# Overlapping the mean-square matmuls with the first attention projections, and the last head's attention tail with the first merge projections on TensorE

A Trainium2 kernel in raw Bass, reviewed for correctness before it was run.

## The reference

~~~python
import math
import jax, jax.numpy as jnp
from jax import lax
import numpy as np
D_MODEL = 1024
BATCH = 1
SEQ = 256
DEPTH = 1
MOBA_HEADS = 8
MOBA_HEAD_DIM = 128
MOBA_WIDTH = MOBA_HEADS * MOBA_HEAD_DIM
MOBA_BLOCK = 256
MOBA_TOPK = 3
MOBA_QUERY_CHUNK = 64
DN_HEADS = 8
DN_KEY_DIM = 128
DN_VALUE_DIM = 128
DN_QK = DN_HEADS * DN_KEY_DIM
DN_V = DN_HEADS * DN_VALUE_DIM
DN_CONV = 4
DN_CHUNK = 64
IN_SIZES = (MOBA_WIDTH, MOBA_WIDTH, MOBA_WIDTH, DN_QK, DN_QK, DN_V, DN_V, DN_HEADS, DN_HEADS, D_MODEL, D_MODEL)
IN_WIDTH = sum(IN_SIZES)
N_EXPERTS = 64
N_GROUPS = 8
TOPK_GROUPS = 4
TOP_K = 8
EXPERT_DIM = 256
SHARED_DIM = 256
ROUTED_SCALE = 2.5
DISPATCH_BLOCK = 128
LN_EPS = 1e-5
RMS_EPS = 1e-6
L2_EPS = 1e-6
DEEPNORM_ALPHA = (2 * DEPTH) ** 0.25
DEEPNORM_BETA = (8 * DEPTH) ** -0.25
kernel_name = "moba_gdn_gated_merge_moe_deepnorm"
def layer_norm(x, g, b):
    xf = x.astype(jnp.float32)
    mu = jnp.mean(xf, axis=-1, keepdims=True)
    xc = xf - mu
    var = jnp.mean(xc * xc, axis=-1, keepdims=True)
    y = xc * lax.rsqrt(var + LN_EPS) * g.astype(jnp.float32) + b.astype(jnp.float32)
    return y.astype(x.dtype)
def l2norm(x):
    return x * lax.rsqrt(jnp.sum(x * x, axis=-1, keepdims=True) + L2_EPS)
def moba_attention(q, k, v):
    B, S, H, Dh = q.shape
    BLK, CQ = MOBA_BLOCK, MOBA_QUERY_CHUNK
    Sp = -(-S // BLK) * BLK
    if Sp != S:
        pad = ((0, 0), (0, Sp - S), (0, 0), (0, 0))
        q, k, v = jnp.pad(q, pad), jnp.pad(k, pad), jnp.pad(v, pad)
    NB = Sp // BLK
    NC = Sp // CQ
    qh = q.transpose(0, 2, 1, 3)
    kb = k.transpose(0, 2, 1, 3).reshape(B, H, NB, BLK, Dh)
    vb = v.transpose(0, 2, 1, 3).reshape(B, H, NB, BLK, Dh)
    kmean = jnp.mean(kb.astype(jnp.float32), axis=3)
    gate = jnp.einsum('bhsd,bhnd->bhsn', qh.astype(jnp.float32), kmean)
    qblk = jnp.arange(Sp) // BLK
    past = jnp.arange(NB)[None, :] < qblk[:, None]
    gate = jnp.where(past, gate, -jnp.inf)
    nsel = min(MOBA_TOPK, NB)
    _, sel = lax.top_k(gate, nsel)
    valid = sel < qblk[None, None, :, None]
    def chunks(t):
        return t.reshape(B, H, NC, CQ, t.shape[-1]).transpose(0, 2, 1, 3, 4).reshape(B * NC, H, CQ, t.shape[-1])
    q_c, sel_c, valid_c = chunks(qh), chunks(sel), chunks(valid)
    b_id = jnp.repeat(jnp.arange(B, dtype=jnp.int32), NC)
    c_id = jnp.tile(jnp.arange(NC, dtype=jnp.int32), B)
    scale = Dh ** -0.5
    key_off = jnp.arange(BLK)
    q_off = jnp.arange(CQ)
    h_ix = jnp.arange(H)[:, None, None]
    def attend(args):
        qc, sc, vc, b, c = args
        kbb, vbb = kb[b], vb[b]
        ksel = kbb[h_ix, sc]
        vsel = vbb[h_ix, sc]
        j = (c * CQ) // BLK
        kown, vown = kbb[:, j], vbb[:, j]
        s_sel = jnp.einsum('hqd,hqnkd->hqnk', qc, ksel, preferred_element_type=jnp.float32) * scale
        s_sel = jnp.where(vc[..., None], s_sel, -jnp.inf).reshape(H, CQ, nsel * BLK)
        s_own = jnp.einsum('hqd,hkd->hqk', qc, kown, preferred_element_type=jnp.float32) * scale
        causal = (j * BLK + key_off)[None, :] <= (c * CQ + q_off)[:, None]
        s_own = jnp.where(causal[None], s_own, -jnp.inf)
        p = jax.nn.softmax(jnp.concatenate([s_sel, s_own], axis=-1), axis=-1)
        p_sel = p[..., :nsel * BLK].reshape(H, CQ, nsel, BLK).astype(vsel.dtype)
        p_own = p[..., nsel * BLK:].astype(vown.dtype)
        return (jnp.einsum('hqnk,hqnkd->hqd', p_sel, vsel)
                + jnp.einsum('hqk,hkd->hqd', p_own, vown))
    out = lax.map(attend, (q_c, sel_c, valid_c, b_id, c_id))
    out = out.reshape(B, NC, H, CQ, Dh).transpose(0, 1, 3, 2, 4).reshape(B, Sp, H, Dh)
    return out[:, :S]
def causal_depthwise_conv(x, w):
    width, channels = w.shape
    return lax.conv_general_dilated(
        x, w[:, None, :].astype(x.dtype), window_strides=(1,), padding=[(width - 1, 0)],
        dimension_numbers=("NWC", "WIO", "NWC"), feature_group_count=channels)
def chunk_gated_delta_rule(q, k, v, g, beta):
    B, S, H, Dk = q.shape
    Dv = v.shape[-1]
    C = DN_CHUNK
    N = S // C
    def chunks(t):
        return t.reshape(B, N, C, H, t.shape[-1]).transpose(0, 3, 1, 2, 4)
    q, k, v = chunks(q), chunks(k), chunks(v)
    gc = jnp.cumsum(g.reshape(B, N, C, H).transpose(0, 3, 1, 2), axis=-1)
    bt = beta.reshape(B, N, C, H).transpose(0, 3, 1, 2)[..., None]
    kb, vb = k * bt, v * bt
    incl = jnp.tril(jnp.ones((C, C), dtype=bool))
    strict = jnp.tril(jnp.ones((C, C), dtype=bool), -1)
    diff = gc[..., :, None] - gc[..., None, :]
    decay = jnp.where(incl, jnp.exp(jnp.where(incl, diff, 0.0)), 0.0)
    L = jnp.where(strict, jnp.einsum('bhnid,bhnjd->bhnij', kb, k) * decay, 0.0)
    eye = jnp.eye(C, dtype=jnp.float32)
    T = lax.linalg.triangular_solve(L + eye, jnp.broadcast_to(eye, L.shape), left_side=True,
                                    lower=True, unit_diagonal=True)
    u = T @ vb
    w = T @ (kb * jnp.exp(gc)[..., None])
    A = jnp.einsum('bhnid,bhnjd->bhnij', q, k) * decay
    qd = q * jnp.exp(gc)[..., None]
    kd = k * jnp.exp(gc[..., -1:] - gc)[..., None]
    glast = jnp.exp(gc[..., -1])
    xs = (jnp.moveaxis(qd, 2, 0), jnp.moveaxis(kd, 2, 0), jnp.moveaxis(u, 2, 0),
          jnp.moveaxis(w, 2, 0), jnp.moveaxis(A, 2, 0), jnp.moveaxis(glast, 2, 0))
    def step(state, inp):
        qd_i, kd_i, u_i, w_i, a_i, gl_i = inp
        v_new = u_i - jnp.einsum('bhcd,bhde->bhce', w_i, state)
        o = jnp.einsum('bhcd,bhde->bhce', qd_i, state) + jnp.einsum('bhcj,bhje->bhce', a_i, v_new)
        state = state * gl_i[..., None, None] + jnp.einsum('bhcd,bhce->bhde', kd_i, v_new)
        return state, o
    state0 = jnp.zeros((B, H, Dk, Dv), jnp.float32)
    _, o = lax.scan(step, state0, xs)
    return o.transpose(1, 0, 3, 2, 4).reshape(B, S, H, Dv)
def gated_delta_net(q, k, v, z, a, b, conv_w, a_log, dt_bias, norm_w):
    Bsz, S, _ = q.shape
    qkv = jax.nn.silu(causal_depthwise_conv(jnp.concatenate([q, k, v], axis=-1), conv_w))
    qc, kc, vc = jnp.split(qkv, [DN_QK, 2 * DN_QK], axis=-1)
    qf = l2norm(qc.reshape(Bsz, S, DN_HEADS, DN_KEY_DIM).astype(jnp.float32)) * (DN_KEY_DIM ** -0.5)
    kf = l2norm(kc.reshape(Bsz, S, DN_HEADS, DN_KEY_DIM).astype(jnp.float32))
    vf = vc.reshape(Bsz, S, DN_HEADS, DN_VALUE_DIM).astype(jnp.float32)
    beta = jax.nn.sigmoid(b.astype(jnp.float32))
    g = -jnp.exp(a_log.astype(jnp.float32)) * jax.nn.softplus(a.astype(jnp.float32) + dt_bias.astype(jnp.float32))
    o = chunk_gated_delta_rule(qf, kf, vf, g, beta)
    zf = z.reshape(Bsz, S, DN_HEADS, DN_VALUE_DIM).astype(jnp.float32)
    o = o * lax.rsqrt(jnp.mean(o * o, axis=-1, keepdims=True) + RMS_EPS) * norm_w.astype(jnp.float32) * jax.nn.silu(zf)
    return o.reshape(Bsz, S, DN_V).astype(q.dtype)
def token_mixer(x, w_in, conv_w, a_log, dt_bias, norm_w, w_branch_a, w_branch_b, w_out):
    Bsz, S, _ = x.shape
    proj = x @ w_in
    (q_a, k_a, v_a, q_b, k_b, v_b, z_b, a_b, b_b, gate_a, gate_b) = jnp.split(
        proj, np.cumsum(IN_SIZES)[:-1].tolist(), axis=-1)
    heads_a = lambda t: t.reshape(Bsz, S, MOBA_HEADS, MOBA_HEAD_DIM)
    y_a = moba_attention(heads_a(q_a), heads_a(k_a), heads_a(v_a)).reshape(Bsz, S, MOBA_WIDTH)
    y_b = gated_delta_net(q_b, k_b, v_b, z_b, a_b, b_b, conv_w, a_log, dt_bias, norm_w)
    merged = jax.nn.sigmoid(gate_a) * (y_a @ w_branch_a) + jax.nn.sigmoid(gate_b) * (y_b @ w_branch_b)
    return merged @ w_out
def swiglu(x, w_gate, w_up, w_down):
    return (jax.nn.silu(x @ w_gate) * (x @ w_up)) @ w_down
def moe_ffn(x, w_router, router_bias, w_gate_e, w_up_e, w_down_e, w_gate_s, w_up_s, w_down_s):
    Bsz, S, D = x.shape
    xf = x.reshape(-1, D)
    N = xf.shape[0]
    scores = jax.nn.sigmoid(jnp.dot(xf, w_router, preferred_element_type=jnp.float32))
    choice = scores + router_bias.astype(jnp.float32)
    grouped = choice.reshape(N, N_GROUPS, N_EXPERTS // N_GROUPS)
    group_score = jnp.sum(lax.top_k(grouped, 2)[0], axis=-1)
    _, gidx = lax.top_k(group_score, TOPK_GROUPS)
    gmask = jnp.any(gidx[..., None] == jnp.arange(N_GROUPS), axis=1)
    emask = jnp.repeat(gmask, N_EXPERTS // N_GROUPS, axis=1)
    _, eidx = lax.top_k(jnp.where(emask, choice, -jnp.inf), TOP_K)
    wts = jnp.take_along_axis(scores, eidx, axis=1)
    wts = wts / jnp.sum(wts, axis=-1, keepdims=True) * ROUTED_SCALE
    NK = N * TOP_K
    BLK = DISPATCH_BLOCK
    nb = -(-(NK + N_EXPERTS * (BLK - 1)) // BLK)
    P = nb * BLK
    flat_e = eidx.reshape(-1)
    flat_tok = jnp.arange(NK, dtype=jnp.int32) // TOP_K
    flat_w = wts.reshape(-1)
    order = jnp.argsort(flat_e)
    e_sorted = flat_e[order]
    counts = jnp.bincount(flat_e, length=N_EXPERTS)
    padded = (counts + BLK - 1) // BLK * BLK
    start = jnp.cumsum(counts) - counts
    pend = jnp.cumsum(padded)
    pstart = pend - padded
    dest = pstart[e_sorted] + (jnp.arange(NK) - start[e_sorted])
    tok_pad = jnp.full((P,), N, jnp.int32).at[dest].set(flat_tok[order])
    w_pad = jnp.zeros((P,), jnp.float32).at[dest].set(flat_w[order])
    blk_e = jnp.clip(jnp.searchsorted(pend, jnp.arange(nb) * BLK, side='right'), 0, N_EXPERTS - 1)
    x_ext = jnp.concatenate([xf, jnp.zeros((1, D), xf.dtype)], axis=0)
    def expert_block(acc, inp):
        tok, wt, e = inp
        xb = x_ext[tok]
        yb = swiglu(xb, w_gate_e[e], w_up_e[e], w_down_e[e]) * wt[:, None].astype(xb.dtype)
        return acc.at[tok].add(yb), None
    acc, _ = lax.scan(expert_block, jnp.zeros((N + 1, D), x.dtype),
                      (tok_pad.reshape(nb, BLK), w_pad.reshape(nb, BLK), blk_e))
    out = acc[:N] + swiglu(xf, w_gate_s, w_up_s, w_down_s)
    return out.reshape(Bsz, S, D)
def setup_inputs(seed: int = 0) -> dict:
    key = jax.random.key(seed)
    ks = jax.random.split(key, 24)
    def nrm(k, shape, scale):
        return jax.random.normal(k, shape, jnp.float32) * scale
    dt = jnp.exp(jax.random.uniform(ks[4], (DEPTH, DN_HEADS), jnp.float32, math.log(1e-3), math.log(1e-1)))
    return {
        "x": nrm(ks[0], (BATCH, SEQ, D_MODEL), 1.0),
        "w_in": nrm(ks[1], (DEPTH, D_MODEL, IN_WIDTH), D_MODEL ** -0.5),
        "dn_conv_w": nrm(ks[2], (DEPTH, DN_CONV, 2 * DN_QK + DN_V), DN_CONV ** -0.5),
        "dn_a_log": jnp.log(jax.random.uniform(ks[3], (DEPTH, DN_HEADS), jnp.float32, 1.0, 16.0)),
        "dn_dt_bias": jnp.log(jnp.expm1(dt)),
        "dn_norm_w": 1.0 + nrm(ks[5], (DEPTH, DN_VALUE_DIM), 0.02),
        "w_branch_a": nrm(ks[6], (DEPTH, MOBA_WIDTH, D_MODEL), MOBA_WIDTH ** -0.5),
        "w_branch_b": nrm(ks[7], (DEPTH, DN_V, D_MODEL), DN_V ** -0.5),
        "w_out": nrm(ks[8], (DEPTH, D_MODEL, D_MODEL), D_MODEL ** -0.5 * DEEPNORM_BETA),
        "ln1_g": 1.0 + nrm(ks[9], (DEPTH, D_MODEL), 0.02),
        "ln1_b": nrm(ks[10], (DEPTH, D_MODEL), 0.02),
        "w_router": nrm(ks[11], (DEPTH, D_MODEL, N_EXPERTS), D_MODEL ** -0.5),
        "router_bias": nrm(ks[12], (DEPTH, N_EXPERTS), 0.01),
        "w_gate_e": nrm(ks[13], (DEPTH, N_EXPERTS, D_MODEL, EXPERT_DIM), D_MODEL ** -0.5),
        "w_up_e": nrm(ks[14], (DEPTH, N_EXPERTS, D_MODEL, EXPERT_DIM), D_MODEL ** -0.5),
        "w_down_e": nrm(ks[15], (DEPTH, N_EXPERTS, EXPERT_DIM, D_MODEL), EXPERT_DIM ** -0.5 * DEEPNORM_BETA),
        "w_gate_s": nrm(ks[16], (DEPTH, D_MODEL, SHARED_DIM), D_MODEL ** -0.5),
        "w_up_s": nrm(ks[17], (DEPTH, D_MODEL, SHARED_DIM), D_MODEL ** -0.5),
        "w_down_s": nrm(ks[18], (DEPTH, SHARED_DIM, D_MODEL), SHARED_DIM ** -0.5 * DEEPNORM_BETA),
        "ln2_g": 1.0 + nrm(ks[19], (DEPTH, D_MODEL), 0.02),
        "ln2_b": nrm(ks[20], (DEPTH, D_MODEL), 0.02),
    }
def reference(x, w_in, dn_conv_w, dn_a_log, dn_dt_bias, dn_norm_w, w_branch_a, w_branch_b, w_out,
              ln1_g, ln1_b, w_router, router_bias, w_gate_e, w_up_e, w_down_e,
              w_gate_s, w_up_s, w_down_s, ln2_g, ln2_b):
    for l in range(DEPTH):
        mix = token_mixer(x, w_in[l], dn_conv_w[l], dn_a_log[l], dn_dt_bias[l], dn_norm_w[l],
                          w_branch_a[l], w_branch_b[l], w_out[l])
        x = layer_norm(DEEPNORM_ALPHA * x + mix, ln1_g[l], ln1_b[l])
        ffn = moe_ffn(x, w_router[l], router_bias[l], w_gate_e[l], w_up_e[l], w_down_e[l],
                      w_gate_s[l], w_up_s[l], w_down_s[l])
        x = layer_norm(DEEPNORM_ALPHA * x + ffn, ln2_g[l], ln2_b[l])
    return x
_drawn_inputs = setup_inputs
def setup_inputs(seed=0):
    import zlib
    import numpy as np
    out = dict(_drawn_inputs(seed))
    spreads = {}
    factors = {'dn_norm_w': 2.895, 'ln2_g': 2.837, 'ln2_b': 2.949}
    for name, (base, spread) in spreads.items():
        noise = np.random.default_rng([zlib.crc32(name.encode()), seed]).standard_normal(out[name].shape)
        drawn = base * np.exp(spread * noise) if base else spread * noise
        out[name] = __import__('jax').numpy.asarray(drawn.astype(out[name].dtype))
    for name, factor in factors.items():
        out[name] = (out[name] * factor).astype(out[name].dtype)
    return out
~~~

## The kernel before

This version passed the check below.

Parts that the change does not touch are left out, as marked.

~~~python
from contextlib import ExitStack
import numpy as np
import concourse.bass as bass
from concourse import mybir
F32 = mybir.dt.float32
F32R = mybir.dt.float32r
I32 = mybir.dt.int32
BF16 = mybir.dt.bfloat16
ALU = mybir.AluOpType
ACT = mybir.ActivationFunctionType
AX = mybir.AxisListType
P = 128
D = 1024
T = 256
TT = T // P
KC = D // P
H = 8
DH = 128
NE = 64
FE = 256
GROUPS = 8
TOP_G = 4
SLOTS = 64
LEVELS = 7
ALPHA = 2 ** 0.25
LN_EPS = 1e-5
RMS_EPS = 1e-6
L2_EPS = 1e-6
ROUTED_SCALE = 2.5
QK_SCALE = DH ** -0.5
NEG = -1e30
COL = {}
# ... lines 33 to 37 left out
CONST = {}
# ... lines 39 to 43 left out
NCONST = _at
# ... lines 45 to 65 left out
class Steps:
# ... lines 67 to 72 left out
    def settle(self):
        value = self.count
        if self.trip is not None:
            value = self.trip[0] * self.trip[1] + self.count
        self.engine.wait_ge(self.semaphore, value)
# ... lines 78 to 92 left out
def build(nc, ctx, x, w_in, dn_conv_w, dn_a_log, dn_dt_bias, dn_norm_w, w_branch_a, w_branch_b, w_out, ln1_g, ln1_b,
          w_router, router_bias, w_gate_e, w_up_e, w_down_e, w_gate_s, w_up_s, w_down_s, ln2_g, ln2_b, table, out):
    def sem(name):
        return ctx.enter_context(nc.semaphore(name))
    place = {}
    def at(name, shape, offset, dtype=F32):
        t = nc.alloc_sbuf_tensor_at(name, shape, dtype, offset=offset)
        place[name] = offset + -(-int(np.prod(shape[1:])) * (2 if dtype == BF16 else 4) // 32) * 32
        return t
    SLOT = 2048
    RING = 16512
    MIXW = RING + 12 * SLOT * 4
    REST = MIXW + 32768
# ... lines 106 to 121 left out
    TEMP = place["vb"]
# ... lines 123 to 138 left out
    SMALL = max(place["v_act"], place["gtmp"])
    conv_w = at("conv_w", [P, 96], SMALL)
    abT = at("abT", [16, T], place["w_ab"])
    szhi = at("szhi", [P, H, T], place["x_nat"], F32R)
    szlo = at("szlo", [P, H, T], place["kd0"], F32R)
    yalo = at("yalo", [P, H, T], RING + 11 * SLOT * 4, F32R)
    ab = at("ab", [P, TT, 16], place["conv_w"])
# ... lines 146 to 165 left out
    END = place["moment"]
    assert END <= nc.sbuf_usable_end, (END, nc.sbuf_usable_end)
    L = at("L", [P, TT, H, P], RING + 6 * SLOT * 4)
    AT = at("AT", [P, TT, H, P], place["L"])
    LM = at("LM", [P, TT, H, P], place["AT"])
    W = at("W", [P, TT, H, P], place["LM"])
    U = at("U", [P, TT, H, P], place["W"])
    TI = at("TI", [P, TT, H, P], place["U"])
    kq = at("kq", [P, H, 2 * T], place["AT"])
    R = at("R", [P, H, DH], place["AT"])
    osq = at("osq", [P, H, T], place["AT"])
    oT = at("oT", [P, H, T], place["LM"])
    V = at("V", [P, TT, H, DH], place["U"])
# ... lines 179 to 185 left out
    def c(name, n=None):
        a = const[:, CONST[name][0]:CONST[name][1]]
        return a if n is None else a.rearrange("p (n c) -> p n c", n=n)
    ident, levels = c("ident"), c("levels", LEVELS)
    four = [P, 4, P]
    eye = ident.unsqueeze(1).to_broadcast(four)
    bank = [ctx.enter_context(nc.psum_tensor(f"bank{i}", [P, 512], F32)) for i in range(8)]
    x_in, early_in, late_in, vec_in, ln1_in = sem("x_in"), sem("early_in"), sem("late_in"), sem("vec_in"), sem("ln1_in")
    mix_in = [[sem(f"mix_in{b}{k}") for k in range(4)] for b in range(2)]
    const_set = sem("const_set")
    x_turned, xT_vec, xhi_set, xlo_set = sem("x_turned"), sem("xT_vec"), sem("xhi_set"), sem("xlo_set")
    whi_set, wlo_set = sem("whi_set"), [sem("wlo_even_set"), sem("wlo_odd_set")]
# ... lines 198 to 206 left out
    inv_mm, inv_act, inv_vec = sem("inv_mm"), sem("inv_act"), sem("inv_vec")
    scan_mm, scan_act, scan_vec = sem("scan_mm"), sem("scan_act"), sem("scan_vec")
    rms_act, rms_vec, rms_mm = sem("rms_act"), sem("rms_vec"), sem("rms_mm")
    score_done, att_vec = sem("score_done"), sem("att_vec")
    vT_turned, p_turned, pv_done = sem("vT_turned"), sem("p_turned"), sem("pv_done")
    qk_set, vT_set, exp_set, ga_set = sem("qk_set"), sem("vT_set"), sem("exp_set"), sem("ga_set")
    v_set, probT_set, yahi_set, yalo_set = sem("v_set"), sem("probT_set"), sem("yahi_set"), sem("yalo_set")
    szhi_set, szlo_set = sem("szhi_set"), sem("szlo_set")
    gb_set, mer_vec, mhi_set, mlo_set = sem("gb_set"), sem("mer_vec"), sem("mhi_set"), sem("mlo_set")
    ln_act, ln_vec = sem("ln_act"), sem("ln_vec")
# ... lines 217 to 237 left out
    PAIRS, BATCH = NE // 2, 4
# ... lines 239 to 279 left out
    def tile_of(phase, h, k):
# ... lines 281 to 288 left out
        if k == 1:
            before = 0 if isinstance(h, int) and h == 0 else h - 1
            return wo_v[:, bass.ds(before, 1), :].rearrange("p a (k c) -> p (a k) c", k=KC)
        return (wb_v if k == 2 else wa_v)[:, :, bass.ds(h * P, P)]
    GATE_G, GATE_WIDE, GATE_CUM, GATE_ALL = 5, 6, 11, 14
    DIST_BANKS, SCAN_MM, LN_STATS, LN_TILE = 18, 12, 5, 7
    ROUT_SEL, ROUT_MOST = 32, 43
    PASSES = T // SLOTS
    block = ctx.enter_context(nc.Block())
    @block.sync
    def _(sp):
        first = CONST["levels"][0]
        sp.dma_start(x_nat[:], x[0].rearrange("(t p) d -> p t d", p=P)).then_inc(x_in, 16)
        sp.dma_start(const[:, 0:first], table[:, 0:first]).then_inc(early_in, 16)
        sp.dma_start(w_ab[:], w_in_v[:, :, COL["ab"]:COL["ab"] + 16]).then_inc(early_in, 16)
        sp.dma_start(conv_rows[:], dn_conv_w[0].rearrange("j (c p) -> (j c) p", p=P)).then_inc(early_in, 16)
# ... lines 305 to 315 left out
        load(0, 0, 0)
        sp.dma_start(const[:, first:], table[:, first:]).then_inc(late_in, 16)
        load(0, 0, 1)
        def load_expert(pair, b, parts):
# ... lines 320 to 373 left out
    def _(pe):
# ... lines 375 to 395 left out
        last.then_inc(ab_done, 1)
        pe.wait_ge(const_set, 6)
        pe.wait_ge(gate_vec, GATE_G)
        flat_g = decay_g[:].rearrange("p t h -> p (t h)")
        mm(bank[7][:, 0:16], c("tri"), flat_g, start=True, stop=True)
        mm(bank[7][:, 16:32], ones[:], flat_g, start=True, stop=True).then_inc(cum_done, 1)
        pe.wait_ge(xT_vec, 5)
        pe.wait_ge(gate_vec, GATE_WIDE)
        for n in range(TT * H):
            last = mm(bank[3 + n // 4][:, (n % 4) * P:(n % 4 + 1) * P], g_wide[:, n], c("tri"), start=True, stop=True)
            if n % 4 == 3:
                last.then_inc(wide_done, 1)
        def split_in(phase, i, b, k):
            pe.wait_ge(wlo_set[k % 2], i * 4 + (16 * phase + 2 * b + k // 2 + 1))
        def three(dst, left, right, start, stop):
            hi, lo = 0, 1
            for n, (l, r) in enumerate(((hi, hi), (hi, lo), (lo, hi))):
                last = mm(dst, left[l], right[r], start=start and n == 0, stop=stop and n == 2,
                          skip_group_check=True)
            return last
        def project(phase, i, b, k, dst, rhs=(xhi, xlo)):
            split_in(phase, i, b, k)
            for kc in range(KC):
                last = three(dst[:, 0:T], (whi[:, k, kc], wlo[:, k, kc]), (rhs[0][:, kc, :], rhs[1][:, kc, :]),
                             kc == 0, kc == KC - 1)
            last.then_inc(proj_done, 1)
        pe.wait_ge(xlo_set, 4)
        with pe.Fori(0, H // 2) as i:
            for b in range(2):
                h = i * 2 + b
                for n in range(3):
                    pe.wait_ge(conv_step, h * 12 + 4 * (n + 1))
                    project(0, i, b, n, bank[n])
                pe.wait_ge(dist_done, DIST_BANKS)
                pe.wait_ge(act_done, h * 4 + 5)
                pe.wait_ge(vb_done, h * 2 + 2)
                for t in range(TT):
                    last = tr(bank[6][:, t * P:(t + 1) * P], v_act[:, t * P:(t + 1) * P], ident)
                last.then_inc(v_turned, 1)
                project(0, i, b, 3, bank[3])
        def square_sums(i, b):
            h = i * 2 + b
            pe.wait_ge(sq_done, h + 1)
            pe.wait_ge(norm_act, h * 2 + 2)
            mm(bank[b][:], ones[:], sq[:, b], start=True, stop=True).then_inc(sumsq_done, 1)
        def key_products(i, b):
            h = i * 2 + b
            pe.wait_ge(norm_set, h + 3)
            pe.wait_ge(pair_set, h * 6 + 6)
            pe.wait_ge(kd_set, h + 1)
            for t in range(TT):
                both = kn[:, b].rearrange("p (a t c) -> p a t c", a=2, t=TT)[:, :, t, :]
                mm(bank[2 + b][:, t * 2 * P:(t + 1) * 2 * P], kn[:, b, t * P:(t + 1) * P], both,
                   start=True, stop=True)
            tr(bank[4 + b][:, 0:P], kn[:, b, 0:P], ident).then_inc(pair_done, 1)
        for b in range(2):
            square_sums(0, b)
        with pe.Fori(0, H // 2 - 1) as i:
            key_products(i, 0)
            for b in range(2):
                square_sums(i + 1, b)
            key_products(i, 1)
        for b in range(2):
            key_products(H // 2 - 1, b)
        def group(t, g, q):
            return t[:, g // 2, 4 * (g % 2) + q]
        for g in range(4):
            pe.wait_ge(masked, g + 1)
            for q in range(4):
                last = tr(bank[g][:, q * P:(q + 1) * P], group(LM, g, q), ident)
            last.then_inc(lm_turned, 1)
        def grow(j, last_one=False):
            for g in range(4):
                pe.wait_ge(masked, j * 4 + (5 + g))
                pe.wait_ge(inv_vec, j * 4 + (1 + g))
                pe.wait_ge(inv_act, j * 8 + (5 + g))
                for q in range(4):
                    last = mm(bank[g][:, q * P:(q + 1) * P], group(LM, g, q), group(U, g, q), start=True, stop=True)
                last.then_inc(inv_mm, 1)
            for g in range(4):
                pe.wait_ge(inv_act, j * 8 + (9 + g))
                pe.wait_ge(ti_set, g + 1)
                for q in range(4):
                    last = mm(bank[4 + g][:, q * P:(q + 1) * P], group(TI, g, q), group(W, g, q),
                              start=True, stop=True)
                last.then_inc(inv_mm, 1)
            for g in range(4):
                pe.wait_ge(inv_vec, j * 4 + (5 + g))
                if not last_one:
                    for q in range(4):
                        last = tr(bank[g][:, q * P:(q + 1) * P], group(U, g, q), ident)
                    last.then_inc(inv_mm, 1)
        with pe.Fori(0, LEVELS - 2) as j:
            grow(j)
        grow(LEVELS - 2, last_one=True)
        def heads(f, dst, n):
            for q in range(4):
                last = f(4 * n + q, dst[:, q * P:(q + 1) * P])
            last.then_inc(scan_mm, 1)
        pe.wait_ge(inv_act, 8 * LEVELS - 4)
        pe.wait_ge(vb_done, 2 + 2 * H)
        for n in range(2):
            heads(lambda h, o: mm(o, U[:, 0, h], vb[:, 0, h], start=True, stop=True), bank[n], n)
        pe.wait_ge(kd_set, 2 + H)
        for n in range(2):
            pe.wait_ge(scan_act, n + 1)
            heads(lambda h, o: mm(o, kd0[:, h], V[:, 0, h], start=True, stop=True), bank[2 + n], n)
        for n in range(2):
            heads(lambda h, o: mm(o, V[:, 0, h], AT[:, 0, h], start=True, stop=True), bank[4 + n], n)
        for n in range(2):
            pe.wait_ge(scan_act, n + 3)
            heads(lambda h, o: mm(o, kT1[:, h], S1[:, h], start=True, stop=True), bank[6 + n], n)
        for n in range(2):
            pe.wait_ge(scan_vec, 2 + 4 * (n + 1))
            heads(lambda h, o: mm(o, U[:, 1, h], R[:, h], start=True, stop=True), bank[n], n)
        def second_out(h, o):
            mm(o, S1[:, h], qd1[:, h], start=True, stop=False)
            return mm(o, V[:, 1, h], AT[:, 1, h], start=False, stop=True)
        for n in range(2):
            pe.wait_ge(scan_act, n + 5)
            heads(second_out, bank[2 + n], n)
        for n in range(4):
            pe.wait_ge(rms_act, n + 1)
            pe.wait_ge(scan_vec, 10 if n >= 2 else 2)
            mm(bank[4 + n][:], ones[:], osq[:, 2 * n:2 * n + 2].rearrange("p a t -> p (a t)"),
               start=True, stop=True).then_inc(rms_mm, 1)
        def prob_turn(h):
            pe.wait_ge(att_vec, h * 9 + 7)
            for n in range(3):
                last = tr(bank[5][:, n * P:(n + 1) * P], prob[:, n], ident)
            last.then_inc(p_turned, 1)
        def prob_value(h):
            pe.wait_ge(probT_set, h + 1)
            pe.wait_ge(v_set, h + 1)
            if not (isinstance(h, int) and h == 0):
                pe.wait_ge(yalo_set, h)
            mm(bank[6][:, 0:P], v_nat[:, 0], probT[:, 0], start=True, stop=True)
            mm(bank[6][:, P:T], v_nat[:, 0], probT[:, 1], start=True, stop=False)
            mm(bank[6][:, P:T], v_nat[:, 1], probT[:, 2], start=False, stop=True).then_inc(pv_done, 1)
        def attend(i, b, first=False):
            h = i * 2 + b
            if not first:
                pe.wait_ge(qk_set, h * 2)
            project(1, i, b, 0, bank[0])
            if not first:
                prob_turn(h - 1)
            project(1, i, b, 1, bank[1])
            if not first:
                pe.wait_ge(vT_set, h)
            project(1, i, b, 2, bank[2])
            if not first:
                prob_value(h - 1)
            pe.wait_ge(qk_set, h * 2 + 2)
            if not first:
                pe.wait_ge(att_vec, h * 9 - 8)
            mm(bank[4][:, 0:P], qkT[:, 0, 0:P], qkT[:, 1, 0:P], start=True, stop=True)
            mm(bank[4][:, P:3 * P], qkT[:, 0, P:T], qkT[:, 1, :], start=True, stop=True).then_inc(score_done, 1)
            if not first:
                pe.wait_ge(ga_set, h)
            project(1, i, b, 3, bank[3])
            pe.wait_ge(vT_set, h + 1)
            for t in range(TT):
                last = tr(bank[7][:, t * P:(t + 1) * P], vT[:, t * P:(t + 1) * P], ident)
            last.then_inc(vT_turned, 1)
        pe.wait_ge(scan_vec, 12)
        pe.wait_ge(rms_act, 8)
        attend(0, 0, first=True)
        attend(0, 1)
        with pe.Fori(1, H // 2) as i:
            for b in range(2):
                attend(i, b)
        prob_turn(H - 1)
        prob_value(H - 1)
        def project_out(b, last_one=False):
            wide = [w[:, 1].rearrange("p k c -> p (k c)") for w in (whi, wlo)]
            for t in range(TT):
                for s in range(2):
                    last = three(bank[4 + 2 * t + s][:], [m[:, b, t * P:(t + 1) * P] for m in (mhi, mlo)],
                                 [w[:, s * 512:(s + 1) * 512] for w in wide], False, False)
                if last_one:
                    last.then_inc(mixed, 1)
            if not last_one:
                last.then_inc(proj_done, 1)
        def merge(i, b, first=False):
            h = i * 2 + b
            if not first:
                pe.wait_ge(gb_set, h)
            project(2, i, b, 0, bank[0])
            split_in(2, i, b, 1)
            if first:
                for n in range(4):
                    last = mm(bank[4 + n][:], zeros[:, 0:P], zeros[:], start=True, stop=False, skip_group_check=True)
                last.then_inc(proj_done, 1)
            else:
                pe.wait_ge(mlo_set, h)
                project_out(1 - b)
                pe.wait_ge(mer_vec, h * 5)
            project(2, i, b, 2, bank[1], rhs=(szhi, szlo))
            project(2, i, b, 3, bank[2], rhs=(yahi, yalo))
        pe.wait_ge(vT_set, H)
        pe.wait_ge(yalo_set, H)
        pe.wait_ge(v_set, H)
        pe.wait_ge(probT_set, H)
        pe.wait_ge(szlo_set, 4)
        pe.wait_ge(const_set, 7)
        merge(0, 0, first=True)
        merge(0, 1)
        with pe.Fori(1, H // 2) as i:
            for b in range(2):
                merge(i, b)
        pe.wait_ge(wlo_set[1], 2 * 3 * H + 1)
        pe.wait_ge(mlo_set, H)
        project_out(1, last_one=True)
        for t in range(TT):
            pe.wait_ge(ln_vec, LN_TILE * (t + 1))
            for m in range(2):
                for n in range(4):
                    k = 4 * m + n
                    last = tr(bank[2 * t + m][:, n * P:(n + 1) * P], x_nat[:, t, k * P:(k + 1) * P], ident)
                last.then_inc(x1_turned, 1)
            pe.wait_ge(rout_in, 32)
            pe.wait_ge(x1T_act, 2 + t)
            if t == 1:
                pe.wait_ge(x1T_vec, 1)
            for k in range(KC):
                last = mm(bank[4 + 2 * t][0:NE, 0:P], w_rout[:, k], x1T[:, k, t * P:(t + 1) * P],
                          start=(k == 0), stop=(k == KC - 1))
            last.then_inc(log_done, 1)
        for t in range(TT):
            pe.wait_ge(logT_set, t + 1)
            tr(bank[5 + 2 * t][:, 0:NE], logT[:, t * P:(t + 1) * P], ident[0:NE, 0:NE]).then_inc(log_turned, 1)
        def shared(n, dst, f, tokens, chunks=range(KC)):
            for k in chunks:
                last = mm(dst, w_gu_s[:, n, k, f * P:(f + 1) * P], x1T[:, k, tokens],
                          start=(k == 0), stop=(k == KC - 1))
            return last
        pe.wait_ge(shared_in[0], 16)
        shared(0, bank[3][:, 0:T], 0, slice(0, T))
        pe.wait_ge(sco_set, TT)
        for n in range(4):
            last = mm(bank[4 + n][:], zeros[:, 0:P], zeros[:], start=True, stop=False, skip_group_check=True)
        last.then_inc(opened, 1)
        shared(0, bank[3][:, T:2 * T], 1, slice(0, T), range(4))
        pe.wait_ge(rout_step, ROUT_SEL)
        mm(bank[2][:, 0:NE], c("before"), selm[:, 0], start=True, stop=True)
        mm(bank[2][:, NE:2 * NE], c("before"), selm[:, 1], start=True, stop=False)
        mm(bank[2][:, NE:2 * NE], ones[:], selm[:, 0], start=False, stop=True)
        mm(bank[2][:, 2 * NE:3 * NE], ones[:], selm[:, 0], start=True, stop=False)
        mm(bank[2][:, 2 * NE:3 * NE], ones[:], selm[:, 1], start=False, stop=True).then_inc(pos_done, 1)
        shared(0, bank[3][:, T:2 * T], 1, slice(0, T), range(4, KC)).then_inc(sh_done, 1)
        def shared_down(t, n):
            for f in range(2):
                mm(bank[4 + 2 * t + n][:], hsT[:, f, t * P:(t + 1) * P], w_d_s[:, f, n * 512:(n + 1) * 512],
                   start=False, stop=False, skip_group_check=True)
        def gather(step, into=bank[3]):
            for c2 in range(2):
                k = 2 * step + c2
                for n in range(4):
                    last = mm(into[:, c2 * 256:(c2 + 1) * 256], x1r[:, n // 2, n % 2, k], pick[:, n // 2],
                              start=(n == 0), stop=(n == 3))
            last.then_inc(gath_done, 1)
        def scatter(b, part):
            for n in part:
                t, s, half = n // 4, n // 2 % 2, n % 2
                last = mm(bank[4 + 2 * t + s][:], drop[:, b, t * P:(t + 1) * P], yr[:, half, s * 512:(s + 1) * 512],
                          start=False, stop=False, skip_group_check=True)
            return last
        def pair_step(q, i, m, shared_too=False):
            b, n = m % 2, i * 2 + m // 2
            j = q * PAIRS + (i * 4 + m)
            slot = 6 * b
            for a in range(2):
                for w in range(2):
                    pe.wait_ge(exp_in[slot + 3 * a + w], q * 256 + i * 32 + (m // 2) * 16 + 16)
            pe.wait_ge(xg_set, q * 68 + n * 4 + 4)
            pe.wait_ge(hid_set, j + 1)
            tokens = xg[m // 2][:, b]
            for k in range(KC):
                for a in range(2):
                    last = mm(bank[0][64 * a:64 * a + 64, :], tokens[:, k, 64 * a:64 * a + 64],
                              ring[:, slot + 3 * a:slot + 3 * a + 2, k * FE:(k + 1) * FE],
                              start=(k == 0), stop=(k == KC - 1))
            last.then_inc(gu_done, 1)
            pe.wait_ge(pick_set, q * 72 + n * 4 + 6)
            pe.wait_ge(hidT_set, j + 1)
            gather(2 * b)
            pe.wait_ge(ylo_set, j * 2 + 2)
            pe.wait_ge(drop_set, j * 2 + 2)
            scatter(1 - b, range(4))
            pe.wait_ge(xg_set, q * 68 + n * 4 + (5 + 2 * b))
            gather(2 * b + 1)
            if shared_too and i == 0:
                pe.wait_ge(shared_in[1], 16)
                shared(1, bank[1][:, 0:P], m // 2, slice(m % 2 * P, (m % 2 + 1) * P)).then_inc(sh_done, 1)
            elif shared_too:
                pe.wait_ge(shared_in[2], 16)
                shared_down(m // 2, m % 2)
            else:
                scatter(1 - b, range(4, 6))
            pe.wait_ge(xg_set, q * 68 + n * 4 + (6 + 2 * b))
            for t in range(TT):
                last = tr(bank[3][:, t * P:(t + 1) * P], wpick[:, m // 2, t, b * P:(b + 1) * P], ident)
            last.then_inc(wp_turned, 1)
            if shared_too:
                scatter(1 - b, range(4, 6))
            pe.wait_ge(hid_set, j + 2)
            pe.wait_ge(drop_set, j * 2 + 4)
            for f in range(2):
                last = tr(bank[3][:, f * P:(f + 1) * P], hid[:, f], ident)
            last.then_inc(hid_turned, 1)
            scatter(1 - b, range(6, 8)).then_inc(scat_done, 1)
            pe.wait_ge(hidT_set, j + 2)
            if shared_too and i == 0:
                pe.wait_ge(hsT_set, m + 1)
            for a in range(2):
                pe.wait_ge(exp_in[slot + 3 * a + 2], q * 256 + i * 32 + (m // 2) * 16 + 16)
            for s in range(2):
                for f in range(2):
                    for a in range(2):
                        last = mm(bank[1 + s][64 * a:64 * a + 64, :], hidT[:, f, 64 * a:64 * a + 64],
                                  ring[:, slot + 3 * a + 2, f * D + s * 512:f * D + (s + 1) * 512],
                                  start=(f == 0), stop=(f == 1))
            last.then_inc(down_done, 1)
        def expert_pass(q, shared_too=False):
            pe.wait_ge(pick_set, q * 72 + 2)
            for step in range(4):
                if shared_too:
# ... lines 723 to 726 left out
                    gather(step, bank[step])
                else:
                    if step == 0:
                        pe.wait_ge(hidT_set, q * PAIRS + 1)
                    else:
                        pe.wait_ge(xg_set, q * 68 + step)
                    gather(step)
            if shared_too:
                for i in range(2):
                    for m in range(4):
                        pair_step(q, i, m, shared_too=True)
            with pe.Fori(2 if shared_too else 0, NE // 8) as i:
                for m in range(4):
                    pair_step(q, i, m)
# ... lines 741 to 756 left out
    def _(act):
        A = nc.scalar.activation
# ... lines 759 to 778 left out
        s.then(A(g_e[:, :, 0:H], g_abs[:], ACT.Exp, scale=-1.0))
        act.wait_ge(const_set, 6)
        s.did(A(g_e[:, :, 0:H], g_e[:, :, 0:H], ACT.Ln, bias=one[:]))
        s.did(A(alog[:], alog[:], ACT.Exp))
# ... lines 783 to 841 left out
        def inverse_out(j, last_one=False):
            for g in range(4):
                act.wait_ge(inv_mm, j * 12 + (13 + g))
                A(rows(W, g), bank[g][:], ACT.Copy).then_inc(inv_act, 1)
            for g in range(0 if last_one else 4):
                act.wait_ge(inv_mm, j * 12 + (21 + g))
                A(rows(TI, g), bank[g][:], ACT.Copy).then_inc(inv_act, 1)
# ... lines 849 to 862 left out
        act.wait_ge(scan_mm, SCAN_MM)
        act.wait_ge(scan_vec, 12)
        def pair(t, n):
            return t[:, 2 * n:2 * n + 2].rearrange("p h t -> p (h t)")
        for n in range(4):
            A(pair(osq, n), pair(oT, n), ACT.Square).then_inc(rms_act, 1)
        for n in range(4):
            act.wait_ge(rms_mm, n + 1)
            A(pair(osq, n), bank[4 + n][:], ACT.Ln, scale=1.0 / DH, bias=eps_rms[:]).then_inc(rms_act, 1)
        act.wait_ge(rms_act, 8)
        for n in range(4):
            A(pair(osq, n), pair(osq, n), ACT.Exp, scale=-0.5).then_inc(rms_act, 1)
        for n in range(4):
            act.wait_ge(rms_vec, n + 5)
            A(pair(szhi, n), pair(szT, n), ACT.Copy).then_inc(szhi_set, 1)
        def prob_out(h):
            if not (isinstance(h, int) and h == 0):
                act.wait_ge(pv_done, h)
            act.wait_ge(p_turned, h + 1)
            A(probT[:].rearrange("p a c -> p (a c)"), bank[5][:, 0:3 * P], ACT.Copy).then_inc(probT_set, 1)
        def value_out(h):
            act.wait_ge(pv_done, h + 1)
            A(yahi[:, bass.ds(h, 1)].rearrange("p a t -> p (a t)"), bank[6][:, 0:T], ACT.Copy).then_inc(yahi_set, 1)
        def attend(i, b, first=False):
            h = i * 2 + b
            for n in range(2):
                split_next(1, i, b, n)
                if n == 0 and not first:
                    act.wait_ge(score_done, h)
                A(qkT[:, n], bank[n][:, 0:T], ACT.Copy).then_inc(qk_set, 1)
            if not first:
                prob_out(h - 1)
            split_next(1, i, b, 2)
            if not first:
                act.wait_ge(vT_turned, h)
            A(vT[:], bank[2][:, 0:T], ACT.Copy).then_inc(vT_set, 1)
            if not first:
                value_out(h - 1)
            act.wait_ge(att_vec, h * 9 + 4)
# ... lines 902 to 904 left out
            split_next(1, i, b, 3)
            if not first:
                act.wait_ge(att_vec, h * 9)
            A(gtmp[:, 0], bank[3][:, 0:T], ACT.Exp, scale=-1.0).then_inc(ga_set, 1)
            act.wait_ge(vT_turned, h + 1)
            A(v_nat[:].rearrange("p t c -> p (t c)"), bank[7][:, 0:T], ACT.Copy).then_inc(v_set, 1)
        nc.scalar.preload_act_table_set("exp_and_others")
        attend(0, 0, first=True)
        attend(0, 1)
        with act.Fori(1, H // 2) as i:
# ... lines 915 to 918 left out
        def merge(i, b, tiles=range(4)):
            h = i * 2 + b
            act.wait_ge(proj_done, i * 8 + (4 * (2 * H + b) + 1))
            if isinstance(h, int) and h == 0:
                act.wait_ge(att_vec, 9 * H)
            else:
                act.wait_ge(mer_vec, h * 5 - 2)
            A(gtmp[:, 0], bank[0][:, 0:T], ACT.Exp, scale=-1.0).then_inc(gb_set, 1)
# ... lines 927 to 969 left out
        def expert_pass(q, shared_too=False):
            act.wait_ge(gu_done, q * PAIRS + 1)
            for step in range(4):
                evacuate(q, 0, step, 0, bank[step] if shared_too else bank[3])
            with act.Fori(0, NE // 8) as i:
                for m in range(4):
# ... lines 976 to 1027 left out
    def _(dve):
# ... lines 1029 to 1035 left out
        for t, value in ((ones[:], 1.0), (one[:], 1.0), (eps_l2[:], L2_EPS), (eps_rms[:], RMS_EPS),
                         (eps_ln[:], LN_EPS), (smx[:], 0.0)):
            v.memset(t, value).then_inc(const_set, 1)
        for b in range(4):
            dve.wait_ge(x_turned, b + 1)
# ... lines 1041 to 1085 left out
        def convolve(i):
            for b in range(2):
                h = i * 2 + b
                for n, first in enumerate((16, 8, 0)):
                    def tap(j):
                        return conv_w[:, bass.ds(h + (j * 24 + first), 1)]
                    dve.wait_ge(proj_done, h * 4 + (n + 1))
                    dve.wait_ge(act_done, h * 4 + (n + 1))
                    s_conv.then(v.tensor_scalar(acc[:, n], bank[n][:, 0:T], tap(3), None, ALU.mult))
                    for d in range(1, 4):
                        f = s_conv.then if d < 3 else s_conv.did
                        f(v.scalar_tensor_tensor(acc[:, n, d:T], bank[n][:, 0:T - d], tap(3 - d), acc[:, n, d:T],
                                                 ALU.mult, ALU.add))
# ... lines 1099 to 1164 left out
        for n in range(2):
            dve.wait_ge(scan_mm, n + 5)
            v.tensor_copy(oT[:, 4 * n:4 * n + 4, 0:P], bank[4 + n][:].rearrange("p (h c) -> p h c", h=4)).then_inc(
                scan_vec, 1)
        for h in range(H):
            dve.wait_ge(scan_mm, h // 4 + 7)
            v.scalar_tensor_tensor(R[:, h], bank[6 + h // 4][:, (h % 4) * P:(h % 4 + 1) * P],
                                   nbeg[:, H + h:H + h + 1], vb[:, 1, h], ALU.mult, ALU.add).then_inc(scan_vec, 1)
        for n in range(2):
            dve.wait_ge(scan_mm, n + 11)
            v.tensor_copy(oT[:, 4 * n:4 * n + 4, P:T], bank[2 + n][:].rearrange("p (h c) -> p h c", h=4)).then_inc(
                scan_vec, 1)
        dve.wait_ge(scan_vec, 10)
        v.memset(zeros[:], 0.0).then_inc(const_set, 1)
        def pair(t, n):
            return t[:, 2 * n:2 * n + 2].rearrange("p h t -> p (h t)")
        for n in range(4):
            dve.wait_ge(rms_act, 9 + n)
            v.tensor_tensor(pair(oT, n), pair(oT, n), pair(osq, n), ALU.mult).then_inc(rms_vec, 1)
        for n in range(4):
# ... lines 1185 to 1187 left out
        for n in range(4):
            dve.wait_ge(szhi_set, n + 1)
            v.tensor_tensor(pair(szlo, n), pair(szT, n), pair(szhi, n).bitcast(F32), ALU.subtract).then_inc(szlo_set, 1)
        s = Steps(dve, att_vec)
        def value_low(h):
            dve.wait_ge(yahi_set, h + 1)
            v.tensor_tensor(row(yalo, h), bank[6][:, 0:T], row(yahi, h).bitcast(F32), ALU.subtract).then_inc(
                yalo_set, 1)
        def attend(i, b, first=False):
            h = i * 2 + b
            split_next(1, i, b, 0)
            if not first:
                value_low(h - 1)
            dve.wait_ge(score_done, h + 1)
# ... lines 1202 to 1214 left out
            s.did(v.reciprocal(row(sga, h), gtmp[:, 0]))
        attend(0, 0, first=True)
        attend(0, 1)
        with dve.Fori(1, H // 2) as i:
# ... lines 1219 to 1225 left out
        def merge(i, b, last=False):
# ... lines 1227 to 1229 left out
            s2.then(v.reciprocal(gtmp[:, 0], gtmp[:, 0]))
            if not last:
                split_next(2, i, b, 0)
            dve.wait_ge(proj_done, i * 8 + (4 * (2 * H + b) + 3))
            s2.did(v.tensor_tensor(gtmp[:, 1], bank[1][:, 0:T], gtmp[:, 0], ALU.mult))
            if not last:
                split_next(2, i, b, 2)
            dve.wait_ge(proj_done, i * 8 + (4 * (2 * H + b) + 4))
            if not (isinstance(h, int) and h == 0):
                dve.wait_ge(mlo_set, h)
            s2.then(v.tensor_tensor(merged[:], bank[2][:, 0:T], row(sga, h), ALU.mult))
# ... lines 1241 to 1317 left out
        s.then(v.tensor_scalar(places, places, 1.0, None, ALU.subtract))
        def places_of(first, buffer, before):
            spread = [P, BATCH, SLOTS]
            slots = c("slot").unsqueeze(1).to_broadcast(spread)
            for t in range(TT):
                v.tensor_tensor(pick[:, t].rearrange("p (e s) -> p e s", e=BATCH),
                                pos[:, t, bass.ds(first, BATCH)].unsqueeze(2).to_broadcast(spread), slots,
                                ALU.is_equal).then_inc(pick_set, 1)
            dve.wait_ge(pick_set, before + 2)
            for t in range(TT):
                v.tensor_tensor(wpick[:, buffer, t].rearrange("p (e s) -> p e s", e=BATCH),
                                pick[:, t].bitcast(F32).rearrange("p (e s) -> p e s", e=BATCH),
                                wgt[:, t, bass.ds(first, BATCH)].unsqueeze(2).to_broadcast(spread),
                                ALU.mult).then_inc(pick_set, 1)
        def pair_step(q, i, m, shared_too=False):
# ... lines 1333 to 1357 left out
        def expert_pass(q, shared_too=False):
# ... lines 1359 to 1366 left out
            if shared_too:
                dve.wait_ge(gsh_set, 1)
                for m in range(4):
                    pair_step(q, 0, m, shared_too=True)
            with dve.Fori(1 if shared_too else 0, NE // 8) as i:
                for m in range(4):
                    pair_step(q, i, m)
# ... lines 1374 to 1382 left out
_INS = ["x", "w_in", "dn_conv_w", "dn_a_log", "dn_dt_bias", "dn_norm_w", "w_branch_a", "w_branch_b", "w_out", "ln1_g",
        "ln1_b", "w_router", "router_bias", "w_gate_e", "w_up_e", "w_down_e", "w_gate_s", "w_up_s", "w_down_s",
        "ln2_g", "ln2_b"]
def kernel(**inputs):
# ... lines 1387 to 1391 left out
    args = [nc.dram_tensor(name, a.shape, mybir.dt.from_np(a.dtype), kind="ExternalInput").ap()
            for name, a in arrays.items()]
    out = nc.dram_tensor("out", inputs["x"].shape, F32, kind="ExternalOutput").ap()
# ... lines 1395 to 1397 left out
~~~

## The change

The change fills two TensorE bubbles. The four mean-square matmuls of the RMS norm move between the first attention head's projections, so TensorE projects while ScalarE squares. The last head's probability transposes and value product move behind the first merge projections, which do not depend on them. Each wait moves down to the first instruction that needs it, and the first merge trip no longer waits for an output-weight tile that it does not multiply.

~~~diff
--- before.py
+++ after.py
@@ -513,9 +513,9 @@
             return mm(o, V[:, 1, h], AT[:, 1, h], start=False, stop=True)
         for n in range(2):
             pe.wait_ge(scan_act, n + 5)
             heads(second_out, bank[2 + n], n)
-        for n in range(4):
+        def mean_squares(n):
             pe.wait_ge(rms_act, n + 1)
             pe.wait_ge(scan_vec, 10 if n >= 2 else 2)
             mm(bank[4 + n][:], ones[:], osq[:, 2 * n:2 * n + 2].rearrange("p a t -> p (a t)"),
                start=True, stop=True).then_inc(rms_mm, 1)
@@ -536,15 +536,24 @@
             h = i * 2 + b
             if not first:
                 pe.wait_ge(qk_set, h * 2)
             project(1, i, b, 0, bank[0])
-            if not first:
+            if first:
+                mean_squares(0)
+                mean_squares(1)
+            else:
                 prob_turn(h - 1)
             project(1, i, b, 1, bank[1])
-            if not first:
+            if first:
+                mean_squares(2)
+                mean_squares(3)
+                pe.wait_ge(scan_vec, 12)
+            else:
                 pe.wait_ge(vT_set, h)
             project(1, i, b, 2, bank[2])
-            if not first:
+            if first:
+                pe.wait_ge(rms_act, 8)
+            else:
                 prob_value(h - 1)
             pe.wait_ge(qk_set, h * 2 + 2)
             if not first:
                 pe.wait_ge(att_vec, h * 9 - 8)
@@ -556,17 +565,13 @@
             pe.wait_ge(vT_set, h + 1)
             for t in range(TT):
                 last = tr(bank[7][:, t * P:(t + 1) * P], vT[:, t * P:(t + 1) * P], ident)
             last.then_inc(vT_turned, 1)
-        pe.wait_ge(scan_vec, 12)
-        pe.wait_ge(rms_act, 8)
         attend(0, 0, first=True)
         attend(0, 1)
         with pe.Fori(1, H // 2) as i:
             for b in range(2):
                 attend(i, b)
-        prob_turn(H - 1)
-        prob_value(H - 1)
         def project_out(b, last_one=False):
             wide = [w[:, 1].rearrange("p k c -> p (k c)") for w in (whi, wlo)]
             for t in range(TT):
                 for s in range(2):
@@ -580,25 +585,27 @@
             h = i * 2 + b
             if not first:
                 pe.wait_ge(gb_set, h)
             project(2, i, b, 0, bank[0])
-            split_in(2, i, b, 1)
             if first:
+                prob_turn(H - 1)
+                pe.wait_ge(szlo_set, 4)
+                project(2, i, b, 2, bank[1], rhs=(szhi, szlo))
+                prob_value(H - 1)
+                pe.wait_ge(yalo_set, H)
+                pe.wait_ge(v_set, H)
+                pe.wait_ge(const_set, 7)
                 for n in range(4):
                     last = mm(bank[4 + n][:], zeros[:, 0:P], zeros[:], start=True, stop=False, skip_group_check=True)
                 last.then_inc(proj_done, 1)
             else:
+                split_in(2, i, b, 1)
                 pe.wait_ge(mlo_set, h)
                 project_out(1 - b)
                 pe.wait_ge(mer_vec, h * 5)
-            project(2, i, b, 2, bank[1], rhs=(szhi, szlo))
+                project(2, i, b, 2, bank[1], rhs=(szhi, szlo))
             project(2, i, b, 3, bank[2], rhs=(yahi, yalo))
         pe.wait_ge(vT_set, H)
-        pe.wait_ge(yalo_set, H)
-        pe.wait_ge(v_set, H)
-        pe.wait_ge(probT_set, H)
-        pe.wait_ge(szlo_set, 4)
-        pe.wait_ge(const_set, 7)
         merge(0, 0, first=True)
         merge(0, 1)
         with pe.Fori(1, H // 2) as i:
             for b in range(2):
~~~

## The check

The check is the build for the chip, then a run in the instruction-level simulator with its race detector on. The run must end, and the outputs must be finite and agree with the reference within bounds. The ways it can end:

A. it passes
B. a data race: two accesses to the same memory (SBUF, PSUM or DRAM) that nothing orders, a PSUM bank conflict among them
C. a semaphore race: a wait that different increments can meet, or an increment or clear that is not ordered with a wait and can change what the wait sees
D. deadlock or hang: instructions wait on each other for ever, whether the build finds the cycle, the simulator stops, or the run times out
E. NaN or inf turns up in an output or on the way
F. wrong values: finite, but they differ from the reference by more than the check allows
G. a read of memory that was never written or still holds another tile's data, or an access out of bounds
H. the build refuses the kernel: no space, an operand or instruction that the hardware rules do not allow, or a check of the builder such as low-precision accumulation
I. the chip stops the program with an error

## The review, before the run

**RMS and attention side**
- Banks 0 and 1: `project(1, i, b, 0, bank[0])` now runs before `scan_vec` 12. The scan's last data in these banks is the `U[:,1]·R` product. TensorE already waited for `scan_act` 5 and 6 before `second_out`, so both are free.
- Banks 2 and 3: DVE reads them under `scan_vec` 11 and 12. `pe.wait_ge(scan_vec, 12)` still precedes `project(..., 2, bank[2])`.
- Banks 4 to 7: `mean_squares` keeps its own waits. `rms_act` 8 is waited before the scores (bank 4) and the V transpose (bank 7).
- `osq`: Square waits for `SCAN_MM` = 12, and Ln waits for `rms_mm`. Both are unchanged.
- Deadlock: projections k=0 and k=1 need the two `wlo_set` semaphores at 17, which the last phase-0 head's splits supply. Before `rms_mm`, TensorE waits for nothing from ScalarE's attention code. No cycle found.

**Last head and first merge**
- Bank 0 and bank 1 are free through `qk_set` 16, and bank 2 through `vT_set` 8.
- The zeroing of banks 4 to 7 follows `probT_set` 8, `yalo_set` 8, `v_set` 8 and `const_set` 7. The scores in bank 4 are covered by `att_vec` 70 inside `prob_turn`.
- ScalarE's last `prob_out` needs `p_turned` 8, which now follows `project(2,0,0,0)`. That projection needs only splits made in the last attention trip, so there is no cycle.
- `proj_done` was 65 (k=0), 66 (zeros), 67 (k=2), 68 (k=3). It is now 65 (k=0), 66 (k=2), 67 (zeros), 68 (k=3). DVE waits for 67 before bank 1 and 68 before bank 2, so both stay correct, as does TensorE's use of `whi[:,2]`.
- Numerics and shapes are unchanged, since the same matmuls have the same operands.

**Place of least trust: the dropped `split_in(2, 0, 0, 1)`**

`whi[:, k]` is written by ScalarE. The engine computing `wlo[:, k]` then reads it. For k=1, no visible ScalarE wait covers that reader directly. The cover appears to be transitive: `split_in` makes TensorE wait for `wlo_set`, TensorE increments `proj_done`, and ScalarE's `split_next` waits for `proj_done` before it overwrites the tile.

In the first merge, tile k=1 is not multiplied. Before the change, `split_in` followed by the zero matmuls' `proj_done` increment still formed this handshake. The wait was `wlo_set[1] >= 33`, then `proj_done` = 66.

Now 66 comes from `project(2, 0, 0, 2)`, which waits only for `wlo_set[0] >= 34`. TensorE's previous odd wait is 32, for tile (1, 7, 3). The next is 34, before k=3, which leads to `proj_done` 68. ScalarE's split of tile (2, 1, 1) into `whi[:, 1]` should need only 66, judging by how `attend` relies on `split_next` to make `bank[n]` readable.

The even semaphore would cover the odd one if a single engine made both halves. The code points to two:
- There are separate `wlo_even_set` and `wlo_odd_set` semaphores.
- DVE's merge shows only `split_next(2, i, b, 0)` and `(…, 2)`, both skipped on the last trip, although `wlo_set[1]` must still reach 49.
- The Trainium skill's ScalarE page gives ACTIVATE as func(scale·in + bias) with a per-partition bias, so ScalarE is not the tensor subtractor.

That leaves GpSimd for odd k. The skill's architecture overview says engines are ordered only by semaphores. GpSimd's read of `whi[:, 1]` for tile (2, 0, 1) is then unordered with ScalarE's overwrite.

Other possible paths do not close it. `att_vec` 72 is DVE's. The load of tile (2, 1, 1) goes to the other `mix_in` buffer, so its reuse should depend on tile (1, 7, 1), value 31. `mlo_set` for head 0 comes later.

In time the read finishes long before the overwrite, so values would be right. A detector that works from ordering would still report it. The doubt is the hidden body of ScalarE's `split_next`, which might wait on `wlo_set` itself.

Chances: A 29%, B 58%, C 4%, D 4%, E 1%, F 2%, G 1%, H 1%, I 0%.

Forecast: B

## The result

The version failed with a data race.

~~~text
RaceCondition: Single-core race (core 0)
WRITE(whi_53) without proper synchronization with prior op READ(whi_53) which is Pool instruction #45, but this WRITE is only synchronized with Pool instructions through #44.
Prior Instruction I-4857 :  PL TensorTensor wait:S[whi_set]>=R[Pool_tmp_4854] out=[dt.float32r@wlo_54_set+1024:[[4096, 128], [1, 1024]]] in=[dt.float32@mixw_50_set+1024:[[8192, 128], [1, 1024]], dt.float32@whi_53_set+1024:[[4096, 128], [1, 1024]]] op=AluOpType.subtract  update:S[wlo_odd_set]++1
Current Instruction I-4332 : ACT Activation wait:S[mix_in11]>=144 out=[dt.float32r@whi_53_set+1024:[[4096, 128], [1, 1024]]] in=[dt.float32@mixw_50_set+5120:[[8192, 128], [1, 1024]], 0, 1, 0] func=ActivationFunctionType.Copy  update:S[whi_set]++1
~~~

## The repair

A later version passed the same check. Against the failing version:

~~~diff
--- before.py
+++ after.py
@@ -583,18 +583,19 @@
                 last.then_inc(proj_done, 1)
         def merge(i, b, first=False):
             h = i * 2 + b
             if not first:
                 pe.wait_ge(gb_set, h)
             project(2, i, b, 0, bank[0])
             if first:
                 prob_turn(H - 1)
                 pe.wait_ge(szlo_set, 4)
+                split_in(2, i, b, 1)
                 project(2, i, b, 2, bank[1], rhs=(szhi, szlo))
                 prob_value(H - 1)
                 pe.wait_ge(yalo_set, H)
                 pe.wait_ge(v_set, H)
                 pe.wait_ge(const_set, 7)
                 for n in range(4):
                     last = mm(bank[4 + n][:], zeros[:, 0:P], zeros[:], start=True, stop=False, skip_group_check=True)
                 last.then_inc(proj_done, 1)
             else:
~~~

## Why

**Which accesses.** ScalarE writes `whi[:, 1]` (`whi_53_set+1024`) from `mixw_50_set+5120` after `S[mix_in11]>=144`. With four 1024-element tiles per buffer, 5120 is buffer 1, k=1. The value 144 is 9 × 16, the ninth load of that slot. Phases 0 and 1 use it four times each, so the write is the split of phase 2, head 1, k=1.

The earlier Pool read takes `mixw_50_set+1024`, buffer 0, k=1, and increments `wlo_odd_set`. The k=1 tile before head 1's is head 0's, which fits. The step from Pool #44 to #45 agrees with `wlo_set[1]` going from 32 to 33. The other twelve Pool instructions are not counted out here.

**How the order was lost.** Pool computes the odd low halves. ScalarE's reuse of a `whi` tile appears to be ordered behind Pool only through TensorE: `split_in` waits for `wlo_set`, a later matmul increments `proj_done`, and ScalarE waits for `proj_done`.

Phases 0 and 1 make 64 `proj_done` increments. The first merge trip then runs as follows:

| | passing version | failing version |
|---|---|---|
| 65 | k=0 | k=0 |
| before 66 | `split_in(2, i, b, 1)`: odd ≥ 33 | no odd wait |
| 66 | zero matmuls | k=2, even ≥ 34 only |
| 67 | k=2 | zero matmuls |
| 68 | k=3, odd ≥ 34 | k=3, odd ≥ 34 |

The change moved `split_in(2, i, b, 1)` into the `else` branch. TensorE's newest odd wait before 66 and 67 is then 32, for phase 1, head 7, k=3. Even tiles cannot stand in, because DVE's merge splits k=0 and k=2 on another engine. `split_in` looked like a wait for data that the first trip never multiplies, but it also carried the acknowledgement from Pool.

**What the runs say of ScalarE's threshold.** Its body is not shown. If the order runs through `proj_done`, the threshold must be above 65, since the passing version reaches 65 before `split_in`. It must be below 68, since 68 already follows odd ≥ 34. That leaves 66 or 67.

**The repair.** Its one line, `split_in(2, i, b, 1)` before `project(2, i, b, 2, bank[1], rhs=(szhi, szlo))`, puts odd ≥ 33 ahead of 66 and therefore of 67. It cures the missing order: ScalarE again cannot pass until Pool's read has completed.

The moved `mean_squares`, the relocated `prob_turn` and `prob_value`, the spread-out waits and the exchange of 66 and 67 all remain in the passing repair. The check finds no fault in them.

**Not settled.** The exact ScalarE threshold is open. So is whether the reload of the first `mixw` buffer was also left unordered; only one report is printed.

## On a chip

The hazard is real in principle, since the Trainium skill's architecture overview says the engines run independently and are ordered only by semaphores. By the code, though, a late Pool read would spoil only head 0's `wlo[:, 1]`, which no matmul uses: the first trip runs zeroing matmuls in place of the output projection, and `merge(0, 1)` waits for odd ≥ 35, after Pool has written that tile again. Wrong output from this pair is therefore not expected on a chip (not run).

## The review in hindsight

The forecast was right, and the deciding step was to treat the dropped `split_in(2, 0, 0, 1)` as an acknowledgement between two other engines, not as a wait for TensorE's own data. Counting 33 against 32 and 34, and 66 against 68, then named the tile and the direction that the tool reported. Placing the odd splits on GpSimd from two semaphore names, DVE's visible `split_next` calls and the form of ACTIVATE was an inference, and the message's `PL TensorTensor` with `wlo_odd_set` confirms it.

One step is weaker than it reads: "In time the read finishes long before the overwrite, so values would be right." No timing was shown for that. The firmer argument was already in the code: head 0's k=1 tile is never multiplied, so its low half is dead whichever way the race goes.

## What to carry to other kernels

Before deleting or moving a wait because the waiting engine does not use the data, check whether a later increment by that engine lets a third engine overwrite the buffer. Write the increments of the shared counter before and after the change, and beside each the newest wait from every producer that precedes it. When two engines fill alternate tiles under separate semaphores, a wait on one semaphore does not by itself cover the other. A special first trip that skips the work still needs the handshake, as the one-line repair here restores it, or another wait that orders the same accesses.
